# A change to a kernel

A Trainium2 kernel in raw Bass for eight cores. Each change is traced through the code before it is run; then its result is given, and at the end why.

## The inputs

From the reference program:

~~~python
D_MODEL = 1024
BATCH = 16
SEQ = 2048
DEPTH = 2
N_MIXERS = 2
N_HGRN_LAYERS = (DEPTH + N_MIXERS - 1) // N_MIXERS
N_CONV_LAYERS = DEPTH // N_MIXERS
MEM_LEN = 256
HGRN_HEADS = 8
HGRN_DIM = D_MODEL // HGRN_HEADS
HGRN_CHUNK = 64
CONV_WIDTH = 31
XATTN_HEADS = 4
XATTN_DIM = D_MODEL // XATTN_HEADS
D_FF = 2816
RMS_EPS = 1e-6
LN_EPS = 1e-5
kernel_name = "hgrn2_conformer_conv_interleaved_macaron_memxattn"
def setup_inputs(seed: int = 0) -> dict:
    key = jax.random.key(seed)
    ks = iter(jax.random.split(key, 40))
    D, F, L = D_MODEL, D_FF, DEPTH
    nA, nB = N_HGRN_LAYERS, N_CONV_LAYERS
    def w(shape, fan_in):
        return jax.random.normal(next(ks), shape, jnp.float32) * (fan_in ** -0.5)
    def gain(shape):
        return 1.0 + 0.02 * jax.random.normal(next(ks), shape, jnp.float32)
    def bias(shape):
        return 0.02 * jax.random.normal(next(ks), shape, jnp.float32)
    return {
        "x": jax.random.normal(next(ks), (BATCH, SEQ, D), jnp.float32),
        "mem": jax.random.normal(next(ks), (BATCH, MEM_LEN, D), jnp.float32),
        "ffn1_norm": gain((L, D)),
        "ffn1_w_in": w((L, D, 2 * F), D),
        "ffn1_w_out": w((L, F, D), F),
        "mix_norm": gain((L, D)),
        "hgrn_w_in": w((nA, D, 4 * D), D),
        "hgrn_head_norm": gain((nA, D)),
        "hgrn_w_out": w((nA, D, D), D),
        "hgrn_lb_logits": 0.1 * jax.random.normal(next(ks), (nA + 1, D), jnp.float32),
        "conv_w_in": w((nB, D, 2 * D), D),
        "conv_b_in": bias((nB, 2 * D)),
        "conv_dw": w((nB, CONV_WIDTH, D), CONV_WIDTH),
        "conv_dw_b": bias((nB, D)),
        "conv_ln_g": gain((nB, D)),
        "conv_ln_b": bias((nB, D)),
        "conv_w_out": w((nB, D, D), D),
        "conv_b_out": bias((nB, D)),
        "xattn_norm": gain((L, D)),
        "xattn_wq": w((L, D, D), D),
        "xattn_wkv": w((L, D, 2 * D), D),
        "xattn_wo": w((L, D, D), D),
        "ffn2_norm": gain((L, D)),
        "ffn2_w_in": w((L, D, 2 * F), D),
        "ffn2_w_out": w((L, F, D), F),
        "mem_norm": gain((D,)),
        "final_norm": gain((D,)),
    }
~~~

## The kernel

This version passes the check below. Parts that the changes do not touch are left out, as marked.

~~~python
import numpy as np
import concourse.bass as bass
import concourse.mybir as mybir
from concourse.bass_utils import run_bass_kernel_spmd
F32 = mybir.dt.float32
BF16 = mybir.dt.bfloat16
AF = mybir.ActivationFunctionType
ALU = mybir.AluOpType
D = 1024
KC = 8
FF = 2816
FC = 22
# ... lines 13 to 16 left out
RMS_EPS = 1e-6
# ... lines 18 to 22 left out
ENGS = ("pe", "act", "dve", "pool", "sp")
class Bank:
    __slots__ = ("vid", "i", "n", "lo")
    def __init__(self, vid, n, lo):
        self.vid = vid
        self.i = None
# ... lines 29 to 37 stand in the diff
    TBL_COST = 1300.0
    TBL_AGE = 6000.0
    TBL_LOOK = 1300.0
    def __init__(self):
        self.ops = []
        self.last_w = {}
# ... lines 44 to 46 left out
    def bank(self, n=1, lo=0):
# ... lines 48 to 50 left out
    def op(self, eng, fn, reads=(), writes=(), dma=False, d=None, nbytes=0, tbl=None, part=False, after=(), brk=False):
        idx = len(self.ops)
        deps = set(after)
        bank = None
        for k in reads:
            w = self.last_w.get(k)
            if w is not None:
                deps.add(w)
            if k[0] == "ps":
                bank = k[1]
                self.bank_ops.setdefault(bank, []).append(idx)
        for k in writes:
            w = self.last_w.get(k)
            if w is not None:
                deps.add(w)
            deps.update(self.readers.get(k, ()))
            if k[0] == "ps":
                bank = k[1]
# ... lines 69 to 77 stand in the diff
        for k in writes:
            self.last_w[k] = idx
            self.readers[k] = set()
        return idx
    def schedule(self):
        import heapq
        ops = self.ops
        node_of = [0] * len(ops)
        nodes = []
        cur_pe = None
        for i, o in enumerate(ops):
            if o["eng"] == "pe" and cur_pe is not None and o["bank"] == nodes[cur_pe]["bank"] and not o["brk"]:
                n = cur_pe
                nodes[n]["ops"].append(i)
            else:
                n = len(nodes)
                nodes.append(dict(eng=o["eng"], ops=[i], bank=o["bank"], pri=i, tbl=o["tbl"], load=None))
                if o["eng"] == "pe":
# ... lines 96 to 129 left out
        ready = {e: [] for e in ENGS}
# ... lines 131 to 139 left out
        while left:
# ... lines 141 to 152 left out
            while future[e] and future[e][0][0] <= t:
                _, ni = heapq.heappop(future[e])
# ... lines 155 to 159 left out
            if e == "act" and ready[e]:
                cand = sorted(ready[e])
                ok = [c for c in cand if nodes[c[1]]["tbl"] in (None, table)]
                first = cand[0]
# ... lines 164 to 222 left out
            end = tpick + dur
            tfree[e] = end
            if ops[n["ops"][0]]["dma"]:
                nb = ops[n["ops"][0]]["nbytes"]
                dma_free = max(dma_free, end) + nb / self.DMA_BW
                done = dma_free + self.DMA_LAT
            else:
                done = end + (self.PE_LAT if e == "pe" else self.XLAT)
            n["done"] = done
            n["sched"] = True
            n["start"] = tpick
            order[e].extend(n["ops"])
            left -= 1
            b = n["bank"]
            if b is not None:
                bank_left[b] -= 1
                if bank_left[b] == 0:
                    k = b.i
                    holders.discard(b)
                    for q in range(k, k + b.n):
                        phys[q]["busy"] = None
                        phys[q]["free"] = max(nodes[x]["done"] for x in bank_nodes[b])
                        phys[q]["prev"] = b
# ... lines 246 to 252 stand in the diff
            for q in prev:
                ops[nodes[ni]["ops"][0]]["deps"].update(self.bank_ops[q])
        for n in nodes:
            ops[n["ops"][0]]["load"] = n["load"]
        self.order = order
        self.span = max(n["done"] for n in nodes)
        self.nodes = nodes
        return order
    def emit(self, sems, dma_sems):
        ops = self.ops
        order = self.schedule()
        prev = None
        for i in order["pool"]:
            if not ops[i]["dma"]:
                if prev is not None and (ops[i]["part"] or ops[prev]["part"]):
                    ops[i]["deps"].add(prev)
# ... lines 269 to 299 left out
        for e in ENGS:
            for i in order[e]:
                o = ops[i]
                if o["dma"]:
# ... lines 304 to 307 left out
                    o["sem"] = ("dma", s)
                    o["val"] = slot_cnt[s]
                elif o["signal"]:
                    cnt[e] += 1
                    o["sem"] = ("eng", e)
# ... lines 313 to 316 left out
        def semobj(s):
            return dma_sems[s[1]] if s[0] == "dma" else sems[s[1]]
        def run(eng_name, eng):
            waited = {}
            for i in order[eng_name]:
# ... lines 322 to 334 left out
                for s, v in need.items():
                    if waited.get(s, 0) >= v:
                        continue
                    eng.wait_ge(semobj(s), v)
# ... lines 339 to 344 left out
            for i in order[eng_name]:
                o = ops[i]
                if o["dma"]:
                    s = o["sem"]
                    if waited.get(s, 0) < o["val"]:
                        eng.wait_ge(semobj(s), o["val"])
                        waited[s] = o["val"]
        return run
class ABuf:
    def __init__(self, arena, off_bytes, n, dtype):
        esz = 4 if dtype == F32 else 2
        assert off_bytes % 4 == 0
        nb = n * esz
        assert nb % 4 == 0
        self.off = off_bytes
        self.esz = esz
        self.n = n
        a = arena[:, off_bytes // 4:(off_bytes + nb) // 4]
        self.ap = a if dtype == F32 else a.bitcast(BF16)
        assert tuple(self.ap.shape) == (128, n), (self.ap.shape, n)
    def keys(self, lo=0, hi=None):
        hi = self.n if hi is None else hi
        b0 = self.off + lo * self.esz
        b1 = self.off + hi * self.esz
        return [("pg", i) for i in range(b0 // PG, (b1 - 1) // PG + 1)]
class Carver:
    def __init__(self, arena, nbytes):
        self.arena = arena
        self.nbytes = nbytes
        self.off = 0
    base = 0
    def reset(self):
        self.off = self.base
    def take(self, n, dtype):
        esz = 4 if dtype == F32 else 2
        nb = (n * esz + PG - 1) // PG * PG
        assert self.off + nb <= self.nbytes, ("arena overflow", self.off, nb, self.nbytes)
        b = ABuf(self.arena, self.off, n, dtype)
        self.off += nb
        return b
def build(T=2048, NSEQ=2, stages=None, dump=None):
    NT = T // 128
    NB = T // 512
# ... lines 388 to 413 left out
    HNT_B = KC * T * 2
    ARENA_B = HNT_B + 92 * 1024
    from contextlib import ExitStack
    es = ExitStack()
    with es:
        def sb(name, shape, dt):
            return es.enter_context(nc.sbuf_tensor(name, list(shape), dt))
        h = sb("h", [128, NT, D], F32)
        arena = sb("arena", [128, ARENA_B // 4], F32)
        gB = sb("gB", [128, 2, D], F32)
        hn_tok = sb("hn_tok", [128, 2, D], BF16)
        junk = sb("junk", [128, D], BF16)
        ident = sb("ident", [128, 128], BF16)
        ones = sb("ones", [128, 128], BF16)
        maskT = sb("maskT", [128, 128], BF16)
        stat = sb("stat", [128, 3, 32], F32)
# ... lines 430 to 433 left out
        mhalf = sb("mhalf", [128, 4], F32)
        ps = es.enter_context(nc.psum_tensor("ps", [128, 8, 512], F32))
# ... lines 436 to 438 left out
        P = Prog()
        CV = Carver(arena, ARENA_B)
        CV.base = HNT_B
        hnT_buf = ABuf(arena, 0, KC * T, BF16)
        hnT = hnT_buf.ap.rearrange("p (c t) -> p c t", t=T)
# ... lines 444 to 450 stand in the diff
            return [("ps", b)]
        def psb(b):
            return ps[:, b.i, :]
        def psb16(b):
            return ps[:, b.i, :].bitcast(BF16)
        def load_x_tile(sq, tt, after=()):
            return P.op("sp", lambda e: e.dma_start(out=h[:, tt, :], in_=x_d[sq, tt * 128:(tt + 1) * 128, :]), writes=[("h", tt)], dma=True, nbytes=1 << 19, after=after)
        P.op("pool", lambda e: e.memset(identf[:], 0.0), writes=identf_b.keys(), d=280)
        P.op("pool", lambda e: e.affine_select(out=identf[:], in_=identf[:], pattern=[[-1, 128]], compare_op=ALU.not_equal, fill=1.0, base=0, channel_multiplier=1), reads=identf_b.keys(), writes=identf_b.keys(), d=280)
        P.op("pool", lambda e: e.tensor_copy(out=ident[:], in_=identf[:]), reads=identf_b.keys(), writes=["ident"], d=280)
# ... lines 461 to 465 left out
        P.op("pool", lambda e: e.memset(mhalf[:], -0.5), writes=["mhalf"], d=100)
        def load_gain(slot, src, after=()):
            P.op("sp", lambda e: e.dma_start(out=gB[:, slot, :], in_=src.partition_broadcast(128)), writes=[("gB", slot)], dma=True, nbytes=1 << 19, after=after)
        gslot = [0]
        early = stages and stages[0] == "ffn1_0"
        x_at = [load_x_tile(0, 0)]
        if early:
            g_first = gslot[0] % 2
            gslot[0] += 1
# ... lines 475 to 484 stand in the diff
            load_gain(g, gain_src, after)
            return g
        def tile_rstd(tt):
            norm_stats(h[:, tt, :], tt, [("h", tt)])
            rstd_of(tt, 1, tt)
# ... lines 490 to 492 left out
        def norm_block(blk, g, skip_rstd=False):
            if not skip_rstd:
                block_rstd(blk)
            for tt in range(blk * 4, blk * 4 + 4):
                s = tt % 2
                P.op("dve", lambda e, tt=tt, s=s: e.scalar_tensor_tensor(out=hn_tok[:, s, :], in0=h[:, tt, :], scalar=stat[:, 2, tt:tt + 1], in1=gB[:, g, :], op0=ALU.mult, op1=ALU.mult),
                     reads=[("h", tt), ("rstd", tt), ("gB", g)], writes=[("hn_tok", s)], d=1280)
# ... lines 500 to 506 stand in the diff
                else:
                    fn = lambda e, tt=tt, b=b: e.tensor_copy(out=hnT[:, :, tt * 128:(tt + 1) * 128], in_=psb16(b).rearrange("p (c t) -> p c t", t=128))
                P.op(eng, fn, d=(1060 if eng == "act" else 700), reads=psk(b), writes=[k for c in range(KC) for k in hnT_buf.keys(c * T + tt * 128, c * T + (tt + 1) * 128)])
        fin_stage = [ABuf(arena, HNT_B + i * 4096, D, F32) for i in range(6)]
        def final_block(blk, g, sq_i):
            for tt in range(blk * 4, blk * 4 + 4):
                fs = fin_stage[tt % 3 + (3 if tt >= NT // 2 else 0)]
                tile_rstd(tt)
                P.op("dve", lambda e, tt=tt, fs=fs: e.scalar_tensor_tensor(out=fs.ap, in0=h[:, tt, :], scalar=stat[:, 2, tt:tt + 1], in1=gB[:, g, :], op0=ALU.mult, op1=ALU.mult),
                     reads=[("h", tt), ("rstd", tt), ("gB", g)], writes=fs.keys(), d=1280)
                P.op("sp", lambda e, tt=tt, fs=fs: e.dma_start(out=y_d[sq_i, tt * 128:(tt + 1) * 128, :], in_=fs.ap), reads=fs.keys(), writes=[("y", sq_i, tt)], dma=True, nbytes=1 << 19)
                if sq_i + 1 < NSEQ:
                    load_x_tile(sq_i + 1, tt)
        def hnT_keys(blk):
            if blk not in hk_cache:
                hk_cache[blk] = [k for c in range(KC) for k in hnT_buf.keys(c * T + blk * 512, c * T + (blk + 1) * 512)]
            return hk_cache[blk]
        hk_cache = {}
        def wload(dst_ap, src_ap, wkeys, after=()):
            return P.op("pool", lambda e: e.dma_start(out=dst_ap, in_=src_ap), writes=wkeys, dma=True, nbytes=int(np.prod(dst_ap.shape)) * 4, after=after)
# ... lines 527 to 529 left out
        SUPERS = [4, 4, 2, 4, 4, 4]
        class Ffn:
            def __init__(self, which, layer, ends=(False, False)):
# ... lines 533 to 542 left out
                for j, (k, p) in enumerate(order):
                    c0 = sum(SUPERS[:k])
# ... lines 545 to 568 left out
            def load_out(self, after=()):
# ... lines 570 to 573 left out
                return wload(self.wo[c % 4].ap, self.wout[self.seq[c]], self.wo[c % 4].keys(), after)
            def mix(self):
                c = self.mixed
                if c >= len(self.seq):
                    return
                self.mixed += 1
                u = self.wu[c % 4]
# ... lines 581 to 587 stand in the diff
            t0, t1 = 2 * p, 2 * p + 1
            tb = [(b.ap.rearrange("p (k n) -> p k n", n=512), b.keys()) for b in F.tb[p]]
            b11, b12, b21, b22 = x_half(0, t0), x_half(0, t1), x_half(1, t0), x_half(1, t1)
            for o, i0, i1 in ((tb[0], b12, b11), (b12, b22, b12), (tb[1], b22, tb[0]), (tb[2], b21, tb[1])):
                P.op("dve", lambda e, o=o, i0=i0, i1=i1: e.tensor_tensor(out=o[0], in0=i0[0], in1=i1[0], op=ALU.subtract), reads=i0[1] + i1[1], writes=o[1], d=1200)
        def emit_ffn(which, layer, hook, F=None):
            F = F or Ffn(which, layer, (which == 0 and layer == 0, which == 1 and layer == 1))
# ... lines 595 to 598 left out
            def blk_mm(bank, ui, slot, x, start):
                u = F.wu[ui]
                for k in range(4):
                    P.op("pe", lambda e, bank=bank, k=k: e.matmul(psb(bank), lhsT=u.ap[:, slot * 512 + k * 128:slot * 512 + (k + 1) * 128], rhs=x[0][:, k, :], start=(start and k == 0), stop=(k == 3), skip_group_check=not start),
                         reads=u.keys(slot * 512, (slot + 1) * 512) + x[1], writes=psk(bank), brk=(k == 0))
            def snap(bank, s):
                P.op("act", lambda e: e.activation(out=s.ap, in_=psb(bank), func=AF.Copy), reads=psk(bank), writes=s.keys())
            def add(bank, s, o):
                P.op("dve", lambda e: e.tensor_tensor(out=o.ap, in0=psb(bank), in1=s.ap, op=ALU.add), reads=psk(bank) + s.keys(), writes=o.keys())
# ... lines 608 to 627 left out
            def period(q, m):
# ... lines 629 to 636 left out
                if m:
                    add(m.E, m.snap[2], m.up)
                if q:
                    prod(q, 2, q.B, True)
                    add(q.B, q.snap[0], q.snap[0])
                    silu(q.snap[0], q.sg[0])
                    prod(q, 6, q.A, False)
                    snap(q.A, q.snap[1])
                if m:
                    prod(m, 4, m.A, False)
                    P.op("dve", lambda e: e.tensor_tensor(out=m.act.ap[:, 0:512], in0=psb(m.A), in1=m.sg[0].ap, op=ALU.mult), reads=psk(m.A) + m.sg[0].keys(), writes=m.act.keys(0, 512))
# ... lines 648 to 654 stand in the diff
                bo = P.bank()
                n = len(members)
                for j, (c, act) in enumerate(members):
                    wo = F.wo[c % 4]
                    P.op("pe", lambda e, j=j, wo=wo, act=act: e.matmul(psb(bo), lhsT=act.ap[:, t8 * 128:(t8 + 1) * 128], rhs=wo.ap[:, half * 512:(half + 1) * 512], start=(j == 0), stop=(j == n - 1)),
                         reads=act.keys(t8 * 128, (t8 + 1) * 128) + wo.keys(half * 512, (half + 1) * 512), writes=psk(bo))
                P.op("dve", lambda e: e.scalar_tensor_tensor(out=h[:, tt, half * 512:(half + 1) * 512], in0=psb(bo), scalar=0.5, in1=h[:, tt, half * 512:(half + 1) * 512], op0=ALU.mult, op1=ALU.add),
                     reads=psk(bo) + [("h", tt)], writes=[("h", tt)])
# ... lines 663 to 687 left out
            for i in range(len(sets) + 1):
# ... lines 689 to 700 left out
                if old is not None:
                    members.append((old.c, old.act))
                    if old.c == F.groups[old.g][1][-1]:
                        drain(len(todo))
                        assert F.oloaded > old.c
                        queue_out((old.p, members), old.g)
                        members = []
                old = q
            drain(len(todo))
        def emit_xattn(layer, hook):
            wq_d = xa_wq_d[layer]
            wkv_d = xa_wkv_d[layer]
# ... lines 713 to 724 stand in the diff
            wov = wo.ap.rearrange("p (f k n) -> p f k n", f=2, n=512)
            kTv = kT.ap.rearrange("p (c m) -> p c m", m=MEM)
            vv = vsb.ap.rearrange("p (t n) -> p t n", n=D)
            qTv = qT.ap.rearrange("p (c n) -> p c n", n=512)
            oTv = oT.ap.rearrange("p (c n) -> p c n", n=512)
# ... lines 730 to 735 left out
            for i in range(4):
                wv = wkv[i % 2].ap.rearrange("p (k n) -> p k n", n=512)
                if i < 2:
                    for c4 in range(4):
                        b = P.bank()
                        for k in range(KC):
                            P.op("pe", lambda e, b=b, k=k, c4=c4, wv=wv: e.matmul(ps[:, b.i, 0:MEM], lhsT=wv[:, k, c4 * 128:(c4 + 1) * 128], rhs=memnT[:, k, :], start=(k == 0), stop=(k == KC - 1)),
                                 reads=wkv[i % 2].keys() + ["memnT"], writes=psk(b), d=110)
                        P.op("act", lambda e, b=b, c=i * 4 + c4: e.activation(out=kTv[:, c, :], in_=ps[:, b.i, 0:MEM], func=AF.Copy, scale=float(256 ** -0.5)), reads=psk(b), writes=kT.keys())
# ... lines 745 to 777 left out
            for blk in range(NB):
# ... lines 779 to 807 left out
                if blk + 1 < NB:
# ... lines 809 to 817 left out
        def emit_conv(hook):
            NBK = T // 32
            RL = NBK + 2
            HB = NB // 2
            NEX = 4
            UPB = 4224
            EX = HNT_B
            SB = EX + 12288
# ... lines 826 to 833 stand in the diff
            uP = [at(UP + i * UPB, 32 * RL, BF16) for i in range(2)]
            ex = [at(EX + i, 8 * 2 * 128, BF16) for i in (0, 4096, 16384, 8192)]
            us = [at(US + i * 1024, 512, BF16) for i in range(3)]
            wi = [at(WI + i * 4096, 2 * KC * 128, BF16) for i in range(2)]
            sb4 = [(q.ap, q.keys()) for q in [at(SB + i * 1024, 512, BF16) for i in range(3)]] + [(junk[:, 0:512], ["junk"])]
            wout = [[at(p, 4 * 512, BF16) for p in pp] for pp in ((EX + 16384, UP), (WI + 4096,))]
            hF = ABuf(arena, 0, KC * T // 2, F32)
            hFv = hF.ap.rearrange("p (c t) -> p c t", t=T // 2)
            def hv(r, blk):
                return hFv[:, r:r + 2, blk * 256:(blk + 1) * 256], [k for q in (r, r + 1) for k in hF.keys(q * T // 2 + blk * 256, q * T // 2 + (blk + 1) * 256)]
            def pair(ap):
                return ap.rearrange("p (a n) -> p a n", n=256)
# ... lines 846 to 852 stand in the diff
                q = u2f(c, blk)
                return pair(q.ap), q.keys()
            def yv(c, blk):
                if in_hn(c, blk):
                    r = 2 * (7 - c)
                    return hnT[:, r, blk * 512:(blk + 1) * 512], hnT_buf.keys(r * T + blk * 512, r * T + (blk + 1) * 512)
                q = u2f(c, blk)
                return q.ap.bitcast(BF16)[:, 0:512], q.keys(0, 256)
            def lnbuf(r, hf):
                lo = hf * 512 if T // 2 > 512 else 0
                return hFv[:, r, lo:lo + 512], hF.keys(r * T // 2 + lo, r * T // 2 + lo + 512)
# ... lines 864 to 868 left out
            def bout_add(tt):
                P.op("pool", lambda e: e.tensor_tensor(out=h[:, tt, :], in0=h[:, tt, :], in1=gB[:, g, :], op=ALU.add), reads=[("h", tt), ("gB", g)], writes=[("h", tt)], d=2360)
# ... lines 871 to 886 left out
            for i in range(2):
                P.op("pool", lambda e, i=i: e.memset(uP[i].ap.rearrange("p (j b) -> p j b", b=RL)[:, :, 0:1], 0.0), writes=uP[i].keys() + [("upb", i, k) for k in range(NB)], d=130)
            def glu(c, blks):
                v = wi[c % 2].ap.rearrange("p (a k n) -> p a k n", a=2, n=128)
                upv = uP[c % 2].ap.rearrange("p (j b) -> p j b", b=RL)
                for blk in blks:
                    bg = P.bank()
                    ba = P.bank()
                    for (bb, a) in ((bg, 1), (ba, 0)):
                        for k in range(KC):
                            P.op("pe", lambda e, bb=bb, a=a, k=k, blk=blk: e.matmul(psb(bb), lhsT=v[:, a, k, :], rhs=hnT[:, k, blk * 512:(blk + 1) * 512], start=(k == 0), stop=(k == KC - 1)),
                                 reads=wi[c % 2].keys() + hnT_keys(blk), writes=psk(bb))
                    s = us[(c * NB + blk) % 3]
                    z = (c * NB + blk) % 2
                    P.op("act", lambda e, bg=bg, s=s: e.activation(out=s.ap, in_=psb(bg), func=AF.Sigmoid, bias=vecs[:, V_BG, c:c + 1]), reads=psk(bg) + [("vec", V_BG)], writes=s.keys(), tbl=SIGM, d=690)
                    P.op("dve", lambda e, ba=ba, s=s: e.scalar_tensor_tensor(out=s.ap, in0=psb(ba), scalar=vecs[:, V_BA, c:c + 1], in1=s.ap, op0=ALU.add, op1=ALU.mult),
# ... lines 903 to 909 stand in the diff
            def conv(c, blks):
                b = P.bank(n=4)
                up = uP[c % 2]
                lo, n = blks[0] * 16, len(blks) * 16
                for qd in range(4):
                    ea, ek = exq(c, qd)
                    ev = ea.rearrange("p (j w n) -> p j w n", w=2, n=128)
                    for jj in range(8):
                        j = qd * 8 + jj
                        for w in range(2):
                            pos = j * NBK % 512 + lo
                            cl[0] = P.op("pe", lambda e, jj=jj, j=j, w=w, ev=ev, pos=pos: e.matmul(ps[:, b.i + j * NBK // 512, pos:pos + n], lhsT=ev[:, jj, w, :], rhs=up.ap[:, j * RL + 1 - w + lo:j * RL + 1 - w + lo + n], start=(w == 0), stop=(w == 1)),
                                 reads=ek + up.keys() + [("upb", c % 2, k) for k in range(max(0, blks[0] - 1), blks[-1] + 1)], writes=psk(b), d=30, brk=(jj == 0 and w == 0), after=tuple(cl) if j + w == 0 and cl[0] else ())
# ... lines 923 to 926 left out
                def src():
                    return ps[:, b.i:b.i + 4, :].rearrange("p a n -> p (a n)")[:, 0:32 * NBK].rearrange("p (j b) -> p b j", b=NBK)
# ... lines 929 to 954 left out
            def ln(hf):
                r0, r1 = 32 * HALF[hf][0], 32 * (HALF[hf][-1] + 1)
                (m, mk), (v, vk) = lnbuf(6, hf), lnbuf(7, hf)
                P.op("act", lambda e: e.activation(out=m[r0:r1, :], in_=ps[r0:r1, bs.i, :], func=AF.Copy, scale=1.0 / D), reads=psk(bs), writes=mk)
                P.op("dve", lambda e: e.tensor_tensor(out=v[r0:r1, :], in0=m[r0:r1, :], in1=m[r0:r1, :], op=ALU.mult), reads=mk, writes=vk, d=600)
                P.op("dve", lambda e: e.scalar_tensor_tensor(out=v[r0:r1, :], in0=ps[r0:r1, bq.i, :], scalar=1.0 / D, in1=v[r0:r1, :], op0=ALU.mult, op1=ALU.subtract), reads=psk(bq) + vk, writes=vk)
                P.op("act", lambda e: e.activation(out=v[r0:r1, :], in_=v[r0:r1, :], func=AF.Ln, bias=LN_EPS), reads=vk, writes=vk, tbl=LNEXP)
                P.op("act", lambda e: e.activation(out=v[r0:r1, :], in_=v[r0:r1, :], func=AF.Exp, scale=-0.5), reads=vk, writes=vk, tbl=LNEXP)
            def outp(blk):
                (m, mk), (v, vk) = lnbuf(6, blk // HB), lnbuf(7, blk // HB)
                rows = slice(32 * blk, 32 * (blk + 1))
                bm = P.bank()
                br = P.bank()
                for sr, sk, bb in ((m, mk, bm), (v, vk, br)):
                    P.op("pe", lambda e, sr=sr, bb=bb: e.matmul(psb(bb), lhsT=avg32[rows, :].to_broadcast([32, 128]), rhs=sr[rows, :], start=True, stop=True), reads=sk + ["avg32"], writes=psk(bb), d=870)
                rB, rBk = hv(4, blk)
                P.op("act", lambda e: e.activation(out=rB, in_=pair(psb(br)), func=AF.Copy), reads=psk(br), writes=rBk)
                for c in range(KC):
                    n, nk = u2v(c, blk)
                    y, yk = yv(c, blk)
# ... lines 975 to 981 stand in the diff
                for half in range(2):
                    banks = [P.bank() for _ in range(4)]
                    steps = [(c, t4) for c in range(KC) for t4 in range(4)] if blk % HB == 0 else [(c, t4) for t4 in range(4) for c in range(KC)]
                    for c, t4 in steps:
                        y, yk = yv(c, blk)
                        w, wk = woutv[half][c // 4]
                        P.op("pe", lambda e, b=banks[t4], c=c, t4=t4, y=y, w=w: e.matmul(psb(b), lhsT=y[:, t4 * 128:(t4 + 1) * 128], rhs=w[:, c % 4 * 512:(c % 4 + 1) * 512], start=(c == 0), stop=(c == KC - 1)),
# ... lines 989 to 1012 left out
            for blk in range(1, NB):
                outp(blk)
                hook(blk - 1)
            hook(NB - 1)
        def emit_hgrn(hook, mid=None):
            CV.reset()
            HG = 4
# ... lines 1020 to 1026 stand in the diff
            P.op("pool", lambda e: e.memset(rmask.ap.rearrange("p (c t) -> p c t", t=128)[:, :, 0:1], 0.0), reads=rmask.keys(), writes=rmask.keys(), d=100)
            def load_head(hd):
                s = hd % 2
                v = wi[s].ap.rearrange("p (a k n) -> p a k n", a=4, n=128)
                for a in (1, 0, 3, 2):
                    wload(v[:, a], hg_win_d[hd][:, a * KC * 128:(a + 1) * KC * 128].rearrange("p (k n) -> p k n", n=128), wi[s].keys(a * KC * 128, (a + 1) * KC * 128))
            def load_wo(hd):
                wload(wo[hd % HG].ap, hg_wout_d[0][hd * 128:(hd + 1) * 128, :], wo[hd % HG].keys())
            def ch(buf):
                return buf.ap.rearrange("p (t n) -> p t n", n=128)
            def proj(i, hd, blk):
                u = i % 2
                s = hd % 2
                v = wi[s].ap.rearrange("p (a k n) -> p a k n", a=4, n=128)
                def grp(a):
                    bb = P.bank()
                    for k in range(KC):
                        P.op("pe", lambda e, bb=bb, a=a, k=k: e.matmul(psb(bb), lhsT=v[:, a, k, :], rhs=hnT[:, k, blk * 512:(blk + 1) * 512], start=(k == 0), stop=(k == KC - 1)),
                             reads=wi[s].keys(a * KC * 128, (a + 1) * KC * 128) + hnT_keys(blk), writes=psk(bb))
                    return bb
                bf = grp(1)
                P.op("act", lambda e: e.activation(out=TH[u].ap, in_=psb(bf), func=AF.Tanh, scale=-0.5), reads=psk(bf), writes=TH[u].keys(), tbl=SILU)
                bq = grp(0)
                P.op("act", lambda e: e.activation(out=SQ[u].ap, in_=psb(bq), func=AF.Silu), reads=psk(bq), writes=SQ[u].keys(), tbl=SILU)
                bgt = grp(3)
                P.op("act", lambda e: e.activation(out=gs[u].ap, in_=psb(bgt), func=AF.Silu), reads=psk(bgt), writes=gs[u].keys(), tbl=SILU)
                bv = P.bank()
# ... lines 1054 to 1060 stand in the diff
                P.op("act", lambda e: e.activation(out=LF[u].ap, in_=G[u].ap, func=AF.Exp), reads=G[u].keys(), writes=LF[u].keys(), tbl=LNEXP)
                P.op("act", lambda e: e.activation(out=G[u].ap, in_=G[u].ap, func=AF.Exp, scale=-1.0, bias=vecs[:, V_LHO, hd:hd + 1]), reads=G[u].keys() + [("vec", V_LHO)], writes=G[u].keys(), tbl=LNEXP, d=690)
                P.op("pool", lambda e: e.tensor_tensor(out=qg[u].ap, in0=SQ[u].ap, in1=LF[u].ap, op=ALU.mult), reads=SQ[u].keys() + LF[u].keys(), writes=qg[u].keys())
                P.op("dve", lambda e: e.scalar_tensor_tensor(out=kg[u].ap, in0=TH[u].ap, scalar=1.0, in1=G[u].ap, op0=ALU.add, op1=ALU.mult), reads=TH[u].keys() + G[u].keys(), writes=kg[u].keys(), d=820)
                P.op("pool", lambda e: e.tensor_copy(out=egl[:, i % 4, :], in_=LF[u].ap[:, 127::128]), reads=LF[u].keys(), writes=[("egl", i % 4)], d=200)
            def rec(i, hd, blk):
                u = i % 2
# ... lines 1068 to 1084 stand in the diff
                        P.op("dve", lambda e, c=c, cs=cs: e.tensor_copy(out=ch(W[u])[:, c, :], in_=ps[:, bds.i, cs]), reads=psk(bds), writes=W[u].keys(0, 128), d=290)
                        continue
                    pw, pc, pe_ = (W[1 - u], 3, (i - 1) % 4) if c == 0 else (W[u], c - 1, i % 4)
                    P.op("dve", lambda e, c=c, cs=cs, pw=pw, pc=pc, pe_=pe_: e.scalar_tensor_tensor(out=ch(W[u])[:, c, :], in0=ch(pw)[:, pc, :], scalar=egl[:, pe_, pc:pc + 1], in1=ps[:, bds.i, cs], op0=ALU.mult, op1=ALU.add),
                         reads=psk(bds) + pw.keys(pc * 128, (pc + 1) * 128) + [("egl", pe_)], writes=W[u].keys(c * 128, (c + 1) * 128), d=350)
                P.op("pool", lambda e: e.tensor_tensor(out=ch(Sb[u]), in0=ch(W[u]), in1=egl[:, i % 4, :, None].to_broadcast([128, 4, 128]), op=ALU.mult), reads=W[u].keys() + [("egl", i % 4)], writes=Sb[u].keys())
                bo = P.bank()
# ... lines 1092 to 1102 stand in the diff
                P.op("act", lambda e: e.activation(out=rsB[u].ap, in_=psb(bs), func=AF.Ln, bias=RMS_EPS, scale=1.0 / 128), reads=psk(bs), writes=rsB[u].keys(), tbl=LNEXP, d=690)
                P.op("act", lambda e: e.activation(out=rsB[u].ap, in_=rsB[u].ap, func=AF.Exp, scale=-0.5), reads=rsB[u].keys(), writes=rsB[u].keys(), tbl=LNEXP)
                P.op("dve", lambda e: e.scalar_tensor_tensor(out=rsB[u].ap, in0=psb(bo), scalar=vecs[:, V_HN, hd:hd + 1], in1=rsB[u].ap, op0=ALU.mult, op1=ALU.mult), reads=psk(bo) + rsB[u].keys() + [("vec", V_HN)], writes=rsB[u].keys(), d=710)
                ot = ogT[hd % HG][blk]
                P.op("pool", lambda e: e.tensor_tensor(out=ot.ap, in0=rsB[u].ap, in1=gs[u].ap, op=ALU.mult), reads=rsB[u].keys() + gs[u].keys(), writes=ot.keys())
            def outp(hd, blk):
                for t4 in range(4):
                    tt = blk * 4 + t4
                    for half in range(2):
                        b = P.bank()
                        for q in range(HG):
                            P.op("pe", lambda e, b=b, t4=t4, half=half, q=q: e.matmul(psb(b), lhsT=ogT[q][blk].ap[:, t4 * 128:(t4 + 1) * 128], rhs=wo[q].ap[:, half * 512:(half + 1) * 512], start=(q == 0), stop=(q == HG - 1)),
                                 reads=ogT[q][blk].keys() + wo[q].keys(), writes=psk(b))
# ... lines 1116 to 1118 left out
            units = [(hd, blk) for hd in range(KC) for blk in range(NB)]
# ... lines 1120 to 1137 left out
        def emit_mem(sq_i):
            g = gslot[0] % 2
            load_gain(g, mem_norm_d)
            P.op("sp", lambda e: e.dma_start(out=memt[:], in_=mem_d[sq_i].rearrange("(t p) d -> p t d", p=128)), writes=memt_buf.keys(), dma=True, nbytes=1 << 20)
            for mt in range(2):
                norm_stats(memt[:, mt, :], 16 + mt, memt_buf.keys())
            rstd_of(16, 2, "m")
            for mt in range(2):
                s = mt % 2
                P.op("dve", lambda e, mt=mt, s=s: e.scalar_tensor_tensor(out=hn_tok[:, s, :], in0=memt[:, mt, :], scalar=stat[:, 2, 16 + mt:17 + mt], in1=gB[:, g, :], op0=ALU.mult, op1=ALU.mult),
                     reads=memt_buf.keys() + [("rstd", "m"), ("gB", g)], writes=[("hn_tok", s)], d=1280)
# ... lines 1149 to 1155 stand in the diff
        if early:
            first_ffn = Ffn(0, 0, (True, False))
            w0 = first_ffn.load((x_at[2],))
            w1 = first_ffn.load((x_at[5],))
            w2 = first_ffn.load((x_at[7],))
            w3 = first_ffn.load((w1,))
# ... lines 1162 to 1165 left out
        P.op("sp", lambda e: e.dma_start(out=vecs[:, 0:8, :], in_=vec_d.rearrange("p (v c) -> p v c", c=8)), writes=[("vec", v) for v in range(8)], dma=True, nbytes=1 << 15, after=(w2,) if early else ())
        P.op("dve", lambda e: e.tensor_tensor(out=vecs[:, V_LB, :], in0=vecs[:, V_L0, :], in1=vecs[:, V_L1, :], op=ALU.subtract), reads=[("vec", V_L0), ("vec", V_L1)], writes=[("vec", V_LB)])
        P.op("act", lambda e: e.activation(out=vecs[:, V_LB, :], in_=vecs[:, V_LB, :], func=AF.Sigmoid), reads=[("vec", V_LB)], writes=[("vec", V_LB)], tbl=SIGM)
        P.op("dve", lambda e: e.tensor_scalar(out=vecs[:, V_NHO, :], in0=vecs[:, V_LB, :], scalar1=0.5, scalar2=-0.5, op0=ALU.mult, op1=ALU.add), reads=[("vec", V_LB)], writes=[("vec", V_NHO)], d=100)
        P.op("dve", lambda e: e.tensor_scalar(out=vecs[:, V_MID, :], in0=vecs[:, V_LB, :], scalar1=0.5, scalar2=0.5, op0=ALU.mult, op1=ALU.add), reads=[("vec", V_LB)], writes=[("vec", V_MID)], d=100)
# ... lines 1171 to 1219 left out
        def _(e):
            run("sp", e)
        @block.scalar
        def _(e):
            run("act", e)
        @block.vector
        def _(e):
            run("dve", e)
        @block.gpsimd
        def _(e):
            run("pool", e)
        @block.tensor
        def _(e):
# ... lines 1233 to 1270 left out
def kernel(**inputs):
    arrs = host_inputs(inputs)
    B, T, _ = arrs["x"].shape
# ... lines 1274 to 1283 left out
~~~

## The check

Each version is built for the chip and then run in the instruction-level simulator with its race detector on. The run must end, and the outputs must be finite and agree with the reference within bounds. A version can fail by a data race, a semaphore race, a deadlock, NaN or inf, wrong values, a read of memory that it has not written, or a refusal by the build. The simulator fills memory that was never written with NaN and refuses most reads of bytes that still belong to an earlier tile.

## Change 1, to the kernel above

~~~diff
--- before.py
+++ after.py
@@ -29,9 +29,10 @@
         self.n = n
         self.lo = lo
 class Prog:
-    XLAT = 200.0
+    XLAT = 195.0
+    OVERLAP = 95.0
     PE_LAT = 260.0
-    DMA_LAT = 2200.0
+    DMA_LAT = 1600.0
     DMA_BW = 285.0
     NBANK = 8
     MAX_HOLD = 4
@@ -69,9 +70,11 @@
                 self.bank_ops.setdefault(bank, []).append(idx)
         deps.discard(idx)
         if d is None:
-            d = {"pe": 216.0, "act": 600.0, "dve": 710.0, "pool": 1270.0, "sp": 60.0}[eng]
+            d = {"pe": 216.0, "act": 597.0, "dve": 690.0, "pool": 1270.0, "sp": 60.0}[eng]
             if dma and eng == "pool":
-                d = 950.0
+                d = 550.0
+        if eng == "act" or eng == "dve":
+            d -= self.OVERLAP
         self.ops.append(dict(eng=eng, fn=fn, deps=deps, dma=dma, signal=False, d=d, bank=bank, nbytes=nbytes, tbl=tbl, part=part, brk=brk))
         for k in reads:
             self.readers.setdefault(k, set()).add(idx)
@@ -246,7 +249,7 @@
             for s in n["succ"]:
                 m = nodes[s]
                 m["ndep"] -= 1
-                m["ready"] = max(m["ready"], done if m["eng"] != e or ops[n["ops"][0]]["dma"] else (end if e == "pe" else done - 100.0))
+                m["ready"] = max(m["ready"], done if m["eng"] != e or ops[n["ops"][0]]["dma"] else (end if e == "pe" else done))
                 if m["ndep"] == 0:
                     heapq.heappush(future[m["eng"]], (m["ready"], s))
         for ni, prev in self.extra.items():
@@ -444,7 +447,7 @@
         identf_b = ABuf(arena, ARENA_B - 16384, 128, F32)
         onesf_b = ABuf(arena, ARENA_B - 16384 + 512, 128, F32)
         identf, onesf = identf_b.ap, onesf_b.ap
-        memt_buf = ABuf(arena, ARENA_B - 8192, 2 * D, F32)
+        memt_buf = ABuf(arena, HNT_B + 57344 if T == 2048 else ARENA_B - 8192, 2 * D, F32)
         memt = memt_buf.ap.rearrange("p (t d) -> p t d", d=D)
         V_L0, V_L1, V_HN, V_BA, V_BG, V_DWB, V_LNG, V_LNB, V_LB, V_NHO, V_MID, V_LHO = range(12)
         def psk(b):
@@ -475,10 +478,10 @@
             load_gain(g_first, ffn_norm_d[0][0])
         x_at += [load_x_tile(0, tt) for tt in range(1, min(8, NT))]
         def norm_stats(src_tile_ap, col, rkeys):
-            P.op("act", lambda e: e.activation(out=junk[:], in_=src_tile_ap, func=AF.Square, accum_out=stat[:, 0, col:col + 1]), reads=rkeys, writes=[("ss", col), "junk"], d=1250)
+            P.op("act", lambda e: e.activation(out=junk[:], in_=src_tile_ap, func=AF.Square, accum_out=stat[:, 0, col:col + 1]), reads=rkeys, writes=[("ss", col), "junk"], d=1235)
         def rstd_of(c0, n, key):
-            P.op("pool", lambda e: e.tensor_scalar(out=stat[:, 1, c0:c0 + n], in0=stat[:, 0, c0:c0 + n], scalar1=1.0 / D, scalar2=RMS_EPS, op0=ALU.mult, op1=ALU.add), reads=[("ss", c) for c in range(c0, c0 + n)], writes=[("sd", key)], d=200)
-            P.op("pool", lambda e: e.tensor_tensor(out=stat[:, 2, c0:c0 + n], in0=stat[:, 1, c0:c0 + n], in1=mhalf[:, 0:n], op=ALU.pow), reads=[("sd", key), "mhalf"], writes=[("rstd", key)], d=800)
+            P.op("pool", lambda e: e.tensor_scalar(out=stat[:, 1, c0:c0 + n], in0=stat[:, 0, c0:c0 + n], scalar1=1.0 / D, scalar2=RMS_EPS, op0=ALU.mult, op1=ALU.add), reads=[("ss", c) for c in range(c0, c0 + n)], writes=[("sd", key)], d=280)
+            P.op("pool", lambda e: e.tensor_tensor(out=stat[:, 2, c0:c0 + n], in0=stat[:, 1, c0:c0 + n], in1=mhalf[:, 0:n], op=ALU.pow), reads=[("sd", key), "mhalf"], writes=[("rstd", key)], d=640)
         def begin_norm(gain_src, after=()):
             g = gslot[0] % 2
             gslot[0] += 1
@@ -500,7 +503,7 @@
                 b = P.bank()
                 for c in range(KC):
                     P.op("pe", lambda e, c=c, s=s, b=b: e.transpose(out=psb16(b)[:, c * 128:(c + 1) * 128], in_=hn_tok[:, s, c * 128:(c + 1) * 128], identity=ident[:]),
-                         reads=[("hn_tok", s), "ident"], writes=psk(b), d=61)
+                         reads=[("hn_tok", s), "ident"], writes=psk(b), d=56)
                 eng = "act" if tt % 2 == 0 else "dve"
                 if eng == "act":
                     fn = lambda e, tt=tt, b=b: e.activation(out=hnT[:, :, tt * 128:(tt + 1) * 128], in_=psb16(b).rearrange("p (c t) -> p c t", t=128), func=AF.Copy)
@@ -581,7 +584,7 @@
                 def q(i):
                     return u.ap[:, i * 512:(i + 1) * 512], u.keys(i * 512, (i + 1) * 512)
                 for o, i0, i1, op in ((4, 3, 2, ALU.add), (5, 4, 0, ALU.subtract), (3, 0, 3, ALU.subtract), (6, 1, 5, ALU.subtract)):
-                    P.op("dve", lambda e, o=o, i0=i0, i1=i1, op=op: e.tensor_tensor(out=q(o)[0], in0=q(i0)[0], in1=q(i1)[0], op=op), reads=q(i0)[1] + q(i1)[1], writes=q(o)[1], d=350)
+                    P.op("dve", lambda e, o=o, i0=i0, i1=i1, op=op: e.tensor_tensor(out=q(o)[0], in0=q(i0)[0], in1=q(i1)[0], op=op), reads=q(i0)[1] + q(i1)[1], writes=q(o)[1], d=425)
         def x_half(kh, blk):
             return hnT[:, kh * 4:(kh + 1) * 4, blk * 512:(blk + 1) * 512], [k for c in range(kh * 4, kh * 4 + 4) for k in hnT_buf.keys(c * T + blk * 512, c * T + (blk + 1) * 512)]
         def mix_x(F, p):
@@ -648,7 +651,7 @@
                     prod(m, 3, m.E, False)
                     add(m.E, m.snap[1], m.snap[1])
                     silu(m.snap[1], m.sg[1])
-                    P.op("dve", lambda e: e.tensor_tensor(out=m.act.ap[:, 512:1024], in0=m.up.ap, in1=m.sg[1].ap, op=ALU.mult), reads=m.up.keys() + m.sg[1].keys(), writes=m.act.keys(512, 1024), d=350)
+                    P.op("dve", lambda e: e.tensor_tensor(out=m.act.ap[:, 512:1024], in0=m.up.ap, in1=m.sg[1].ap, op=ALU.mult), reads=m.up.keys() + m.sg[1].keys(), writes=m.act.keys(512, 1024), d=425)
             def outtile(grp, t8, half):
                 p, members = grp
                 tt = p * 8 + t8
@@ -713,12 +716,12 @@
             wo_d = xa_wo_d[layer]
             CV.reset()
             wkv = [CV.take(KC * 512, BF16) for _ in range(2)]
+            wo = CV.take(KC * D, BF16)
+            oT = CV.take(KC * 512, BF16)
             wq = CV.take(KC * D, BF16)
-            wo = CV.take(KC * D, BF16)
             kT = CV.take(KC * MEM, BF16)
             vsb = CV.take(2 * D, BF16)
             qT = CV.take(KC * 512, BF16)
-            oT = CV.take(KC * 512, BF16)
             expT = [CV.take(2 * 512, BF16) for _ in range(2)]
             rB = [CV.take(512, F32) for _ in range(2)]
             wqv = wq.ap.rearrange("p (f k n) -> p f k n", f=2, n=512)
@@ -826,8 +829,9 @@
             WI = EX + 20480
             US = WI + 8192
             UP = US + 3072
-            U2 = UP + 2 * UPB
-            U6 = U2 + 6 * 8192
+            U2 = HNT_B + 40960
+            assert UP + 2 * UPB <= U2
+            U6 = U2 + 6 * NB * 2048
             assert U6 + 4096 <= ARENA_B
             def at(pos, n, dt):
                 return ABuf(arena, pos, n, dt)
@@ -846,7 +850,7 @@
             def in_hn(c, blk):
                 return c == 7 or (c == 6 and blk < HB)
             def u2f(c, blk):
-                return at(U2 + c * 8192 + blk * 2048 if c < 6 else U6 + (blk - HB) * 2048, 512, F32)
+                return at(U2 + (blk * 6 + c) * 2048 if c < 6 else U6 + (blk - HB) * 2048, 512, F32)
             def u2v(c, blk):
                 if in_hn(c, blk):
                     return hv(2 * (7 - c), blk)
@@ -903,7 +907,7 @@
                          reads=psk(ba) + s.keys() + [("vec", V_BA)], writes=s.keys(), d=750)
                     P.op("dve", lambda e, s=s, z=z: e.transpose(out=hn_tok[:, z, 0:512], in_=s.ap), reads=s.keys(), writes=[("hn_tok", z)], d=710)
                     P.op("act", lambda e, blk=blk, z=z: e.activation(out=upv[:, :, 1 + blk * 16:1 + (blk + 1) * 16], in_=hn_tok[:, z, 0:512].rearrange("p (b n) -> p n b", n=32), func=AF.Copy),
-                         reads=[("hn_tok", z)], writes=[("upb", c % 2, blk)], d=720)
+                         reads=[("hn_tok", z)], writes=[("upb", c % 2, blk)], d=1060)
             bs = P.bank(lo=4)
             bq = P.bank(lo=4)
             cl = [None]
@@ -975,7 +979,7 @@
                     P.op("dve", lambda e, c=c, n=n: e.scalar_tensor_tensor(out=n, in0=n, scalar=vecs[:, V_DWB, c:c + 1], in1=pair(psb(bm)), op0=ALU.add, op1=ALU.subtract),
                          reads=nk + psk(bm) + [("vec", V_DWB)], writes=nk, d=750)
                     if blk % HB == 0 and c % 2 == 0:
-                        P.op("dve", lambda e, n=n: e.tensor_tensor(out=n, in0=n, in1=rB, op=ALU.mult), reads=nk + rBk, writes=nk, d=700)
+                        P.op("dve", lambda e, n=n: e.tensor_tensor(out=n, in0=n, in1=pair(psb(br)), op=ALU.mult), reads=nk + psk(br), writes=nk, d=710)
                     else:
                         P.op("pool", lambda e, n=n: e.tensor_tensor(out=n, in0=n, in1=rB, op=ALU.mult), reads=nk + rBk, writes=nk, d=1300)
                     P.op("act", lambda e, c=c, n=n, y=y: e.activation(out=pair(y), in_=n, func=AF.Silu, scale=vecs[:, V_LNG, c:c + 1], bias=vecs[:, V_LNB, c:c + 1]), reads=nk + [("vec", V_LNG), ("vec", V_LNB)], writes=nk + yk, tbl=SILU, d=800)
@@ -1020,7 +1024,11 @@
             wi = [CV.take(KC * 512, BF16) for _ in range(2)]
             wo = [CV.take(D, BF16) for _ in range(HG)]
             ogT = [[CV.take(512, BF16) for _ in range(NB)] for _ in range(HG)]
-            SQ, TH, LF, G, W, rsB = [[CV.take(512, F32) for _ in range(2)] for _ in range(6)]
+            SQ, TH, LF, G = [[CV.take(512, F32) for _ in range(2)] for _ in range(4)]
+            if T == 2048:
+                assert CV.off == HNT_B + 57344
+                CV.take(2048, F32)
+            W, rsB = [[CV.take(512, F32) for _ in range(2)] for _ in range(2)]
             gs, qg, kg, vt, scT, kgt, Sb, sqo = [[CV.take(512, BF16) for _ in range(2)] for _ in range(8)]
             rmask = CV.take(512, F32)
             P.op("pool", lambda e: e.memset(rmask.ap, 1.0), writes=rmask.keys(), d=500)
@@ -1054,7 +1062,7 @@
                 for t4 in range(4):
                     for k in range(KC):
                         P.op("pe", lambda e, t4=t4, k=k: e.matmul(ps[:, bv.i, t4 * 128:(t4 + 1) * 128], lhsT=hnT[:, k, blk * 512 + t4 * 128:blk * 512 + (t4 + 1) * 128], rhs=v[:, 2, k, :], start=(k == 0), stop=(k == KC - 1)),
-                             reads=wi[s].keys(2 * KC * 128, 3 * KC * 128) + hnT_keys(blk), writes=psk(bv), d=61)
+                             reads=wi[s].keys(2 * KC * 128, 3 * KC * 128) + hnT_keys(blk), writes=psk(bv), d=56)
                 P.op("dve", lambda e: e.tensor_copy(out=vt[u].ap, in_=psb(bv)), reads=psk(bv), writes=vt[u].keys())
                 P.op("act", lambda e: e.activation(out=LF[u].ap, in_=TH[u].ap, func=AF.Ln, scale=vecs[:, V_NHO, hd:hd + 1], bias=vecs[:, V_MID, hd:hd + 1]), reads=TH[u].keys() + [("vec", V_NHO), ("vec", V_MID)], writes=LF[u].keys(), tbl=LNEXP, d=800)
                 P.op("dve", lambda e: e.tensor_tensor_scan(out=G[u].ap, data0=rmask.ap, data1=LF[u].ap, initial=0.0, op0=ALU.mult, op1=ALU.add), reads=LF[u].keys() + rmask.keys(), writes=G[u].keys(), d=1260)
@@ -1068,17 +1076,17 @@
                 bkt = P.bank()
                 for c in range(4):
                     cs = slice(c * 128, (c + 1) * 128)
-                    P.op("pe", lambda e, cs=cs: e.transpose(out=psb16(bkt)[:, cs], in_=kg[u].ap[:, cs], identity=ident[:]), reads=kg[u].keys() + ["ident"], writes=psk(bkt), d=61)
+                    P.op("pe", lambda e, cs=cs: e.transpose(out=psb16(bkt)[:, cs], in_=kg[u].ap[:, cs], identity=ident[:]), reads=kg[u].keys() + ["ident"], writes=psk(bkt), d=56)
                 P.op("act", lambda e: e.activation(out=kgt[u].ap, in_=psb16(bkt)[:, 0:512], func=AF.Copy), reads=psk(bkt), writes=kgt[u].keys())
                 bsc = P.bank()
                 for c in range(4):
                     cs = slice(c * 128, (c + 1) * 128)
-                    P.op("pe", lambda e, cs=cs: e.matmul(ps[:, bsc.i, cs], lhsT=kg[u].ap[:, cs], rhs=qg[u].ap[:, cs], start=True, stop=True), reads=kg[u].keys() + qg[u].keys(), writes=psk(bsc), d=61)
+                    P.op("pe", lambda e, cs=cs: e.matmul(ps[:, bsc.i, cs], lhsT=kg[u].ap[:, cs], rhs=qg[u].ap[:, cs], start=True, stop=True), reads=kg[u].keys() + qg[u].keys(), writes=psk(bsc), d=56)
                 P.op("dve", lambda e: e.tensor_tensor(out=ch(scT[u]), in0=ps[:, bsc.i, :].rearrange("p (t n) -> p t n", n=128), in1=maskT[:, None, :].to_broadcast([128, 4, 128]), op=ALU.mult), reads=psk(bsc) + ["maskT"], writes=scT[u].keys())
                 bds = P.bank()
                 for c in range(4):
                     cs = slice(c * 128, (c + 1) * 128)
-                    P.op("pe", lambda e, c=c, cs=cs: e.matmul(ps[:, bds.i, cs], lhsT=kgt[u].ap[:, cs], rhs=ch(vt[u])[:, c, :], start=True, stop=True), reads=kgt[u].keys() + vt[u].keys(), writes=psk(bds), d=61)
+                    P.op("pe", lambda e, c=c, cs=cs: e.matmul(ps[:, bds.i, cs], lhsT=kgt[u].ap[:, cs], rhs=ch(vt[u])[:, c, :], start=True, stop=True), reads=kgt[u].keys() + vt[u].keys(), writes=psk(bds), d=56)
                 for c in range(4):
                     cs = slice(c * 128, (c + 1) * 128)
                     if blk == 0 and c == 0:
@@ -1092,11 +1100,11 @@
                 for c in range(4):
                     cs = slice(c * 128, (c + 1) * 128)
                     first = blk == 0 and c == 0
-                    P.op("pe", lambda e, c=c, cs=cs, first=first: e.matmul(ps[:, bo.i, cs], lhsT=ch(vt[u])[:, c, :], rhs=scT[u].ap[:, cs], start=True, stop=first), reads=vt[u].keys() + scT[u].keys(), writes=psk(bo), d=61)
+                    P.op("pe", lambda e, c=c, cs=cs, first=first: e.matmul(ps[:, bo.i, cs], lhsT=ch(vt[u])[:, c, :], rhs=scT[u].ap[:, cs], start=True, stop=first), reads=vt[u].keys() + scT[u].keys(), writes=psk(bo), d=56)
                     if first:
                         continue
                     sp_, sc_ = (Sb[1 - u], 3) if c == 0 else (Sb[u], c - 1)
-                    P.op("pe", lambda e, cs=cs, sp_=sp_, sc_=sc_: e.matmul(ps[:, bo.i, cs], lhsT=ch(sp_)[:, sc_, :], rhs=qg[u].ap[:, cs], start=False, stop=True), reads=sp_.keys() + qg[u].keys(), writes=psk(bo), d=61)
+                    P.op("pe", lambda e, cs=cs, sp_=sp_, sc_=sc_: e.matmul(ps[:, bo.i, cs], lhsT=ch(sp_)[:, sc_, :], rhs=qg[u].ap[:, cs], start=False, stop=True), reads=sp_.keys() + qg[u].keys(), writes=psk(bo), d=56)
                 P.op("act", lambda e: e.activation(out=sqo[u].ap, in_=psb(bo), func=AF.Square), reads=psk(bo), writes=sqo[u].keys())
                 bs = P.bank()
                 P.op("pe", lambda e: e.matmul(psb(bs), lhsT=ones[:], rhs=sqo[u].ap, start=True, stop=True), reads=sqo[u].keys() + ["ones"], writes=psk(bs))
@@ -1149,7 +1157,7 @@
                 b = P.bank()
                 for c in range(KC):
                     P.op("pe", lambda e, c=c, s=s, b=b: e.transpose(out=psb16(b)[:, c * 128:(c + 1) * 128], in_=hn_tok[:, s, c * 128:(c + 1) * 128], identity=ident[:]),
-                         reads=[("hn_tok", s), "ident"], writes=psk(b), d=61)
+                         reads=[("hn_tok", s), "ident"], writes=psk(b), d=56)
                 P.op("dve", lambda e, mt=mt, b=b: e.tensor_copy(out=memnT[:, :, mt * 128:(mt + 1) * 128], in_=psb16(b).rearrange("p (c t) -> p c t", t=128)), reads=psk(b), writes=["memnT"])
         first_ffn = None
         w0 = 0
~~~

### Trace

1. Hunks, in the diff's order.
- Cost model: `XLAT`, `OVERLAP`, `DMA_LAT`, default `d`, same-engine `ready`. These touch issue order and physical bank choice.
- `memt_buf` moves from `ARENA_B - 8192` to `HNT_B + 57344` at T=2048.
- `d` values change in `norm_stats`, `rstd_of`, transposes, `mix`, the ffn multiply, `glu`, and the hgrn and mem PE ops.
- xattn carve order: `wo`, `oT` now come before `wq`.
- conv: `U2` is fixed at `HNT_B + 40960`, `U6 = U2 + 6*NB*2048`, one new assert.
- `u2f` index becomes `(blk*6 + c)*2048`.
- `outp`: the DVE multiply reads `psb(br)` instead of `rB`.
- hgrn: an 8192-byte hole is carved after `G`, with an assert on `CV.off`.

2. Cost model. Can a duration go negative or a dependency vanish? The smallest act/dve `d` printed is 100, and 100-95 = 5. In `op`, `deps` comes from `last_w` and `readers` only, never from `d`. Bank reuse is covered by `ops[...]["deps"].update(self.bank_ops[q])`, and `run` issues `wait_ge` from `need`. The new numbers reorder ready work, and declared hazards keep their waits. The lines that build `need` are left out.

3. Sizes at T=2048: NB=4, HB=2, HNT_B=32768, arena above it 94208. All offsets below are relative to HNT_B. `memt` now spans 57344..65536. PG is left out. It is written by the DMA with `writes=memt_buf.keys()` and read in `norm_stats` and the DVE scale with the same page keys. `keys()` maps absolute offsets to `("pg", i)`, so any aliasing `ABuf` gets RAW, WAR and WAW edges by address. `emit_mem` loads and consumes `memt` within one call, so no later stage's write can come between the load and its reads in program order.

4. Which arena accesses carry no page key? In `glu`, the copy into `upv` declares only `writes=[("upb", c % 2, blk)]`. Old layout: EX=0, SB=12288, WI=20480, US=28672, UP=31744, and uP ends at 31744+8448=40192. These addresses are unchanged. `memt` at 57344 and the new U2 at 40960 lie outside them. The conv matmuls read `up.keys()`, and the memset writes `uP[i].keys()` plus the `upb` keys, so that region has the same edges as before.

5. hgrn assert. `wi` is 2×8192=16384. `wo` is 4×2048=8192, total 24576. `ogT` is 16×1024=16384, total 40960. SQ, TH, LF, G are 8×2048=16384, total 57344. The assert holds if PG pads none of these. Does it? With PG=2048, `ogT` doubles to 32768 and the old total becomes 16384+8192+32768+24576+32768+2048=116736, above 94208, which the passing build could not have carved. So for a power of two PG ≤ 1024, and `CV.off` equals 57344. New total: 57344+8192+8192 (W, rsB)+16384 (eight bf16 pairs)+2048 (`rmask`)=92160 ≤ 94208. Lines 1120 to 1137 are left out, and no further `take` is printed. `identf` and `onesf` at 77824..78848 now alias `kg[0]`, by page key.

6. xattn carve. Same buffers and same sum: 16384+16384+8192+16384+4096+4096+8192+4096+4096=81920. New offsets: wo 16384, oT 32768, wq 40960, kT 57344, vsb 61440..65536, qT 65536. `kT` and `vsb` now alias `memt`. The `kT` write declares `writes=kT.keys()`, so it follows the `memt` readers. It also sits behind `memnT`, which is derived from `memt`. The `vsb` write is left out.

7. conv layout. `UP + 2*UPB` = 40192 ≤ 40960, so the first assert holds. U6 = 40960+49152 = 90112 and U6+4096 = 94208, which equals the arena end, so `<= ARENA_B` holds exactly. `u2f`:
- (c0, blk0) → 40960
- (c5, blk0) → 51200
- (c2, blk1) → 57344
- (c5, blk3) → 40960+23×2048=88064, ending at 90112
- (c6, blk2) → 90112
- (c6, blk3) → 92160..94208

The index blk*6+c takes 0..23 once each, so no two tiles overlap. 40960 is a multiple of PG. `u2v` and `yv` both go through `u2f`. The evacuation of the conv result in lines 929 to 954 is left out. The printed definitions give `U2` one use besides `U6` and the assert, namely `u2f`. `wout` at EX+16384, UP and WI+4096 lies below 40192. `fin_stage` at 0..24576 is untouched.

8. New PSUM read, legality. `tensor_tensor(out=n, in0=n, in1=pair(psb(br)))` on DVE has one PSUM input, fp32, shape [128,2,256], the same view as `pair(psb(bm))` one line above. The Trainium skill, PSUM — Partial Sum Buffer, allows VectorE at most one tensor input from PSUM. `n` is in SBUF, so the op is legal. The data is written by the PE matmul `writes=psk(bb)` with start and stop set, and the new read declares `psk(br)`. The value is the fp32 that ACT copies into `rB`, a view of the F32 buffer `hF`, so the result is the same.

9. New PSUM read, collision. Bank `br` now has two reading engines. ACT runs `activation(out=rB, in_=pair(psb(br)), func=AF.Copy)` with `reads=psk(br), writes=rBk`. DVE runs the multiply with `reads=nk + psk(br), writes=nk`, for blk 0 and 2 and c=0,2,4,6. Does anything order them?
- The old op had `rBk` in its reads and so waited on the ACT copy. That edge is removed.
- In `op`, the reads loop adds only `last_w`. For key `("ps", br)` that is the PE matmul. It also appends to `bank_ops`, which serves later owners of the bank.
- `deps.update(self.readers.get(k, ()))` runs only for writes, so two readers get no edge.
- For blk 0, c=0 the multiply depends on the `scalar_tensor_tensor` on `nk`, `psk(bm)` and `V_DWB`, and on the `br` matmul. None of these passes through the ACT copy.
- Earlier DVE neighbours, such as those of `ln` or the previous block, do not wait on this copy. The pool multiply for c=1 waits on `rBk`, but DVE's c=0 op does not wait on pool.

The Trainium skill, PSUM — Partial Sum Buffer, states that any two engines on one bank × quadrant collide, ScalarE-read with VectorE-read included, with status 1004 and wrong data for readers. Both ops cover all 128 partitions of the bank. Both become ready from the same pair of matmuls: ACT on `br`, DVE on `bm` and then `br`.

10. Does the passing code keep a bank to one reading engine at a time? `bm` is read by DVE only, and `br` was read by ACT only. In hgrn, `bo` has both engines, but chained through `sqo`, `bs` and `rsB`. In `ln`, ACT reads `bs` and DVE reads `bq`. In ffn, bank A's `snap` and the later DVE read are separated by the `prod(m, 4, m.A, False)` write. The new pair is the only printed one with no such chain. The longer hold on `br` adds no third bank to the c loop, which already held `bm`.

11. Weighing. The asserts and space sums of steps 5 to 7 hold, so the build should accept the kernel. The moved buffers stay covered by page keys. The one fault that follows from printed lines is step 9: an ACT read and a DVE read of bank `br` with no semaphore between them, first met in `outp(0)` at c=0 of the first conv stage. The missing edge is structural. An incidental DVE wait on a later ACT count could hide it in all four instances. It is a read-against-read pair, which a detector might let through, and that leaves a real chance of passing. The forecast is a PSUM bank conflict.

Verdict before the run: it fails with a data race (chance of passing: 40 in 100).

### Result

The version failed with a data race.

~~~text
PsumBankConflict: PSUM bank conflict (core 0): DVE READ(ps) and the earlier Activation READ(ps) both use PSUM bank 1, partitions 0-31, and nothing orders them: the earlier instruction is Activation instruction #1349 and engine DVE is only synchronized with Activation instructions through #1348.
Prior Instruction I-3401 : ACT Activation out=[dt.float32@arena_set+4096:[[31744, 128], [1024, 2], [1, 256]]] in=[dt.float32@ps_set+512:[[4096, 128], [1, 512]], 0, 1, 0] func=ActivationFunctionType.Copy  update:S[s_act]++1
Current Instruction I-13307 : DVE TensorTensor out=[dt.float32@arena_set+18432:[[31744, 128], [1, 512]]] in=[dt.float32@arena_set+18432:[[31744, 128], [1, 512]], dt.float32@ps_set+512:[[4096, 128], [1, 512]]] op=AluOpType.mult  update:S[s_dve]++1
~~~

## Trying a fix

Step 9 found this fault. The Activation READ, #1349, is the copy into `rB` (arena+4096, `hv(4, 0)`); the DVE READ is the c=0, blk 0 multiply (arena+18432, byte `U2`), synchronized only through #1348. A repair must restore the dropped `rBk` edge at each such multiply.

~~~diff
--- before.py
+++ after.py
@@ -980,5 +980,5 @@
                          reads=nk + psk(bm) + [("vec", V_DWB)], writes=nk, d=750)
                     if blk % HB == 0 and c % 2 == 0:
-                        P.op("dve", lambda e, n=n: e.tensor_tensor(out=n, in0=n, in1=pair(psb(br)), op=ALU.mult), reads=nk + psk(br), writes=nk, d=710)
+                        P.op("dve", lambda e, n=n: e.tensor_tensor(out=n, in0=n, in1=pair(psb(br)), op=ALU.mult), reads=nk + psk(br) + rBk, writes=nk, d=710)
                     else:
                         P.op("pool", lambda e, n=n: e.tensor_tensor(out=n, in0=n, in1=rB, op=ALU.mult), reads=nk + rBk, writes=nk, d=1300)
~~~

With `rBk` among its reads, every such multiply depends on the ACT copy, the last writer of those pages, and so waits until that read of bank `br` has ended. The version before the change had the same edge and passed, so it closes no cycle, and no space total moves. The remaining risk is a second fault that this stop hid, in the moved `memt`, `U2` or carve order, where some users are left out. A pass is likely. Chance of passing: 88 in 100.

The patched version passed the check.

The run confirms that one more dependency removes the conflict and that no second fault stops the check; the patched version was not run on a chip. The patch cures the fault and keeps the multiply's PSUM operand. It gives up the multiply's freedom to run before or beside the ACT copy, and a later write of the `rB` pages now waits for the multiply too. A repair need not restore the `rBk` edge itself, as the try says: any wait that orders the two engines' reads of `br` would do. The moved buffers and new costs passed together, so no hunk is proven alone.

## Why change 1 failed

In `op`, a read key adds a dependency only on `last_w`; `readers` is consulted only for writes. Before the change, `reads=nk + rBk` gave the multiply its wait on the copy, and only ACT read `br`. The Trainium skill, PSUM — Partial Sum Buffer, has a ScalarE read and a VectorE read collide on one bank and quadrant, so a chip would be at risk whenever the two overlap.

The trace in hindsight. Step 9 decided it, with the right pair, the right missing edge and the right first instance (block 0, c=0). Step 2 says that `deps` comes from `last_w` and `readers` only, but `op` starts it from `set(after)`; no hunk touches `after`, so nothing turned on it.

Step 5 inferred PG ≤ 1024 from the old total 116736 against 94208, PG being left out; the build reached the simulator, so the asserts of steps 5 and 7 held. Steps 2, 6 and 7 rested on left-out lines: the `need` construction, the `vsb` write and the conv evacuation. The patched version keeps those layouts and passes, which settles them for the check only.

Both doubts of step 11 are settled: the detector does flag read against read, and at the reported pair DVE was synchronized one ACT instruction short of the copy. Step 11 speaks of four instances; the blocks and `c` values of step 9 give eight such multiplies in one call of `emit_conv`, and nothing turned on the count. No second fault was named.

To carry over. When a change moves an operand from an SBUF copy back to the PSUM bank it was copied from, list every engine that reads or writes that bank in the same quadrant and find the wait that orders each pair. A tracker that links reads only to the last writer leaves two reading engines unordered unless another chain of waits joins them, and on one bank and quadrant they collide when they overlap in time.
